# A change to a kernel

A Trainium2 kernel in raw Bass. Each change is traced through the code before it is run; then its result is given, and at the end why.

## The inputs

From the reference program:

~~~python
D_MODEL = 1024
BATCH = 1
SEQ = 512
DEPTH = 2
N_MIXERS = 2
N_NSA_LAYERS = (DEPTH + N_MIXERS - 1) // N_MIXERS
N_SSD_LAYERS = DEPTH // N_MIXERS
NSA_HEADS = 16
NSA_HEAD_DIM = 64
NSA_KV_GROUPS = 4
NSA_HEADS_PER_GROUP = NSA_HEADS // NSA_KV_GROUPS
COMP_BLOCK = 32
COMP_STRIDE = 16
COMP_HIDDEN = 256
SEL_BLOCK = 64
N_SELECT = 16
N_LOCAL_BLOCKS = 2
WINDOW = 512
N_BRANCHES = 3
WIN_Q_BLOCK = 128
SEL_Q_BLOCK = 16
NSA_Q_DIM = NSA_HEADS * NSA_HEAD_DIM
NSA_KV_DIM = NSA_KV_GROUPS * NSA_HEAD_DIM
NSA_PROJ_DIM = NSA_Q_DIM + 2 * N_BRANCHES * NSA_KV_DIM + NSA_HEADS * N_BRANCHES
SSD_EXPAND = 2
SSD_D_INNER = SSD_EXPAND * D_MODEL
SSD_HEAD_DIM = 64
SSD_HEADS = SSD_D_INNER // SSD_HEAD_DIM
SSD_GROUPS = 4
SSD_STATE = 128
SSD_CONV = 4
SSD_CHUNK = 128
SSD_CONV_DIM = SSD_D_INNER + 2 * SSD_GROUPS * SSD_STATE
SSD_PROJ_DIM = SSD_D_INNER + SSD_CONV_DIM + SSD_HEADS
FFN_HIDDEN = 2816
FFN_CONV = 3
RMS_EPS = 1e-6
NEG_INF = -1e30
SEL_FORCE = 1e9
DEPTH_2 = 1
CHUNK = 64
def setup_inputs(seed=0):
    out = dict(first_inputs(seed))
    for name, value in second_inputs(seed + 1).items():
        if name != "x":
            out[name + "_2"] = value
    return out
def setup_inputs(seed=0):
    import zlib
    import numpy as np
    out = dict(_drawn_inputs(seed))
    spreads = {}
    factors = {'ssd_conv_b': 3.601, 'ssd_d': 3.685, 'ada_b_2': 3.679, 'norm_gains_2': 8.0}
    for name, (base, spread) in spreads.items():
        noise = np.random.default_rng([zlib.crc32(name.encode()), seed]).standard_normal(out[name].shape)
        drawn = base * np.exp(spread * noise) if base else spread * noise
        out[name] = __import__('jax').numpy.asarray(drawn.astype(out[name].dtype))
    for name, factor in factors.items():
        out[name] = (out[name] * factor).astype(out[name].dtype)
    return out
~~~

## The kernel

This version passes the check below. Parts that the changes do not touch are left out, as marked.

~~~python
from contextlib import ExitStack
import numpy as np
import concourse.bass as bass
from concourse import mybir
F32 = mybir.dt.float32
F32R = mybir.dt.float32r
ALU = mybir.AluOpType
ACT = mybir.ActivationFunctionType
AX = mybir.AxisListType
P = 128
S = 512
NT = S // P
# ... lines 13 to 15 left out
KF = FH // P
# ... lines 17 to 20 left out
SH = 32
CH = 24
DT_AT = CH
NZ = 16
EPS = 1e-6
NEG = -1e30
QSCALE = HD ** -0.5
ADA_SLICE = 768
# ... lines 29 to 35 stand in the diff
SLOTS = 4
RAWS = 3
# ... lines 38 to 40 left out
PHASES = [
    ("NSA_IN", 21, WHOLE, LEAD), ("NSA_OUT", 8, WHOLE, LEAD), ("UP1", 44, WHOLE, LEAD), ("DOWN1", 8, THIRDS, 1),
    ("SSD_IN", 41, WHOLE, LEAD), ("SSD_OUT", 8, HALVES, 2), ("UP2", 44, WHOLE, LEAD), ("DOWN2", 8, THIRDS, 1),
    ("CONV_IN", 24, WHOLE, LEAD), ("CONV_OUT", 8, WHOLE, LEAD), ("UP3", 44, WHOLE, LEAD), ("DOWN3", 8, THIRDS, 1),
]
START, TILES, PARTS, FIRST = {}, {}, {}, {}
PANELS = []
# ... lines 48 to 63 left out
def panel(name, t, p=0):
    lead, parts = FIRST[name], len(PARTS[name])
    return START[name] + (p * lead + t if t < lead else t * parts + p)
# ... lines 67 to 78 left out
EV, MV = {}, {}
_n = 0
for _name, _k in [("NSA_IN", 17), ("UP1", 44), ("SSD_IN", 41), ("UP2", 44), ("CONV_IN", 24), ("UP3", 44)]:
    EV[_name] = _n
# ... lines 83 to 85 left out
    MV[_name] = _n
    _n += 8
(Q_NSA_PRE, Q_NSA_POST, Q_F1_PRE, Q_F1_POST, Q_SSD_PRE, Q_SSD_POST, Q_F2_PRE, Q_F2_POST,
 Q_CONV_PRE, Q_CONV_POST, Q_F3_PRE, Q_F3_POST) = range(12)
# ... lines 90 to 111 left out
USERS, TURN_AT, PACK_AT, SCORE_AT = [], {}, {}, {}
# ... lines 113 to 133 left out
def taken(c):
# ... lines 135 to 137 left out
class Chain:
# ... lines 139 to 144 left out
    def wait(self, value=None):
        self.eng.wait_ge(self.sem, self.n + self.off if value is None else value)
def build(nc, w8, w22, xT, params, heads, w_cmp, w_ada, out):
    with ExitStack() as ctx:
# ... lines 149 to 166 left out
        rstd_b = sb("rstd_b", [P, S])
        ssum = sb("ssum", [P, S])
        sqr = sb("sqr", [P, 2, S])
# ... lines 170 to 182 left out
        xhi = sb("xhi", [P, KD, S], F32R, at(0))
        xlo = sb("xlo", [P, KD, S], F32R, at(16))
        m_x = sb("m_x", [P, KD, S], F32, at(0))
        hid_hi = sb("hid_hi", [P, KF, S], F32R, at(32))
        hid_lo = sb("hid_lo", [P, KF, S], F32R, at(76))
        UP = 516
        upad = sb("upad", [P, 2, UP], F32, at(120))
        sg = sb("sg", [P, S], F32, at(124.125))
        hid = sb("hid", [P, S], F32, at(126.125))
        qb = sb("qb", [P, 8, S], F32, at(32))
        o_hi = sb("o_hi", [P, KD, S], F32R, at(32))
        o_lo = sb("o_lo", [P, KD, S], F32R, at(48))
# ... lines 195 to 223 left out
        yhi = sb("yhi", [P, NZ, S], F32R, at(48))
        ylo = sb("ylo", [P, NZ, S], F32R, at(16))
# ... lines 226 to 240 left out
        dw = sb("dw", [SH, 5, S], F32, at(102))
        cc = sb("cc", [P, KD, S], F32, at(32))
        cy = sb("cy", [P, KD, S], F32, at(48))
        yc_hi = sb("yc_hi", [P, KD, S], F32R, at(64))
        yc_lo = sb("yc_lo", [P, KD, S], F32R, at(80))
        m_conv = sb("m_conv", [P, KD, S], F32, at(96))
        cpad = sb("cpad", [P, UP], F32, at(112))
        cyt = sb("cyt", [P, 2, S], F32, at(115))
        bank = [ctx.enter_context(nc.psum_tensor(f"bank{k}", [P, 512], F32)) for k in range(8)]
# ... lines 250 to 256 left out
        s_lo = sem("weight_lo_made")
        s_pe = sem("panels_multiplied")
        s_ev = sem("in_tiles_taken")
        s_m = sem("out_tiles_taken")
# ... lines 261 to 271 left out
        s_last = sem("last_squares_made")
# ... lines 273 to 280 left out
        s_sg = sem("gates_silu")
        s_hid = sem("hidden_made")
# ... lines 283 to 295 left out
        s_sc = sem("scores_masked")
# ... lines 297 to 330 left out
        s_ein = sem("segments_made")
        s_ee = sem("segment_exps")
        s_xe = sem("spread_exps")
# ... lines 334 to 340 left out
        s_gb = sem("group_rstd_spread")
# ... lines 342 to 358 left out
        def out_done(eng, s):
            if s % 4 == 3:
                eng.wait_ge(s_xt, XT["NSA_OUT"] + s // 4 + 1)
            else:
                eng.wait_ge(s_ol, 3 * (s // 4) + s % 4 + 1)
        def turn_bank_free(eng, n):
            if n >= 2 and USERS[n - 2] == "turn":
                eng.wait_ge(s_tk, turns_to(n - 1))
            elif n >= 2:
                eng.wait_ge(s_csm, USERS[:n - 1].count("score"))
        def gates_of(t):
            at_ = 24 * (t // 4) + 3 * (t % 4)
# ... lines 371 to 376 stand in the diff
            def load(g):
                src, at_, off, nb = PANELS[g]
# ... lines 379 to 381 left out
                panel_of = w8[at_] if src == "w8" else w22[at_][:, off * P:(off + nb) * P]
                sp.dma_start(raw[g % RAWS][:, 0:nb * P], panel_of).then_inc(s_raw[g % RAWS], 16)
# ... lines 384 to 403 left out
        def _(pool):
# ... lines 405 to 426 left out
            def ada(half):
# ... lines 428 to 448 left out
            pool.wait_ge(s_pe, START["SSD_IN"] + 41)
# ... lines 450 to 458 left out
            for c in range(NT):
                tok = slice(c * P, (c + 1) * P)
                for g in range(4):
                    for u in (2 * g, 2 * g + 1) if c else ():
                        pool.wait_ge(s_xe, 8 * (c - 1) + u + 1)
# ... lines 464 to 478 left out
        def _(pe):
# ... lines 480 to 484 left out
            def stats_a(q):
                if q in ON_PE:
                    if q:
                        pe.wait_ge(s_ms, q)
                    for j in range(KD):
                        pe.wait_ge(s_sa, SQ_AT[q] + j + 1)
                        token_sums(sqr[:, j % 2, :], j == 0, j == KD - 1)                            .then_inc(s_pq if j < KD - 1 else s_stat, 1)
                    return
                if q in LAST:
                    pe.wait_ge(s_last, LAST[q])
                    token_sums(sqr[:, 0, :], False, True).then_inc(s_stat, 1)
                    return
                pe.wait_ge(s_sq, SUMMED[q])
                if q:
                    pe.wait_ge(s_ms, q)
                token_sums(ssum, True, True).then_inc(s_stat, 1)
# ... lines 501 to 506 left out
            def spread_ada(s):
                pe.wait_ge(s_ada_k, KD * (s + 1))
                if s:
                    pe.wait_ge(s_mod, s)
                for f in range(ADA_SLICE // P):
                    mm = pe.matmul(bank[6][:, 6 * s + f:6 * s + f + 1], ada_acc[:, s % 2, f * P:(f + 1) * P],
                                   ones[:, 0:1], start=True, stop=True)
                mm.then_inc(s_adap, 1)
            def product(bk, g, kb, k, last, hi, lo):
                w = g % SLOTS
                cols = slice(kb * P, (kb + 1) * P)
                pe.matmul(bk, whi[w][:, cols], hi[:, k, :], start=k == 0, stop=False)
                pe.matmul(bk, whi[w][:, cols], lo[:, k, :], start=False, stop=False)
# ... lines 520 to 534 stand in the diff
                            continue
                        pe.wait_ge(s_xt, XT[name] + off + kb + 1)
                        for t in range(lead):
                            if kb == 0:
                                pe.wait_ge(s_lo, panel(name, t, p) + 1)
                                if p == 0:
                                    bank_free(t)
                            mm = block_of(t, p, kb)
                            if kb == nb - 1:
# ... lines 544 to 556 stand in the diff
                                pe.wait_ge(s_sq, SUMMED[post])
# ... lines 558 to 563 stand in the diff
            pe.wait_ge(s_const, 1)
            for kb in range(KD):
                pe.wait_ge(s_xt, XT["NSA_IN"] + kb + 1)
                for c in range(3):
                    if kb == 0:
                        pe.wait_ge(s_lo, c + 1)
                    mm = product(psum_ap(c), c, kb, kb, kb == KD - 1, xhi, xlo)
                    if kb == KD - 1:
# ... lines 572 to 595 left out
            def compress_in(kv):
# ... lines 597 to 599 left out
                pe.wait_ge(s_ev, kv + 1)
# ... lines 601 to 609 left out
            pe.wait_ge(s_ev, taken(2))
            whole(GATES, 2)
            compress_in(1)
            pe.wait_ge(s_ev, taken(3))
# ... lines 614 to 621 left out
            pe.wait_ge(s_ev, taken(GATES))
# ... lines 623 to 634 left out
            pe.wait_ge(s_ev, taken(K_FIRST))
            whole(Q_FIRST, 3)
            whole(Q_FIRST + 1, 7)
            def scores(s):
                (t, qt), j = step_of(s), s // 16
                n = (qt + 1) * P
                if s % 4 == 0:
                    pe.wait_ge(s_ev, taken(Q_PANEL[t]))
                for r in range(2):
                    for a in range(2):
                        rows, g = slice(a * HD, (a + 1) * HD), 2 * r + a
                        if s:
                            pe.wait_ge(s_sc, 4 * (s - 1) + g + 1)
                        pe.matmul(bank[g][:, 0:n], qb[rows, t, qt * P:(qt + 1) * P], kb_[rows, r, j, 0:n],
                                  start=True, stop=True).then_inc(s_S, 1)
            def compressed_scores(t):
                pe.wait_ge(s_ev, taken(Q_PANEL[t]))
# ... lines 652 to 659 left out
            def turn(s, unit):
                qt, n = step_of(s)[1], TURN_AT[s] + unit
                turn_bank_free(pe, n)
                for k, g in enumerate(turned_units(s)[unit]):
                    pe.wait_ge(s_P, 4 * s + g + 1)
                    for kb in range(qt + 1):
                        at_ = (k * (qt + 1) + kb) * P
# ... lines 667 to 694 left out
            def filler(i):
                for c, kb in FILLER.get(i, ()):
                    if kb == 0:
                        pe.wait_ge(s_lo, c + 1)
                        pe.wait_ge(s_ev, taken(c - 1))
# ... lines 700 to 707 stand in the diff
                    pe.wait_ge(s_gelu, 4)
                    compressed_scores(0)
                if i + 2 < STEPS:
                    scores(i + 2)
                units = turned_units(i) if 0 <= i < STEPS else []
# ... lines 713 to 715 left out
                if i >= STEPS - 1:
                    for kb in range(3):
                        out_ahead(3 * (i - STEPS + 1) + kb)
# ... lines 719 to 721 left out
                    turn_compressed(i // 4)
                if i >= 0 and after_step(i) is not None:
# ... lines 724 to 737 stand in the diff
                for r in range(2):
                    mm = pe.transpose(bank[5][:, (2 * t + r) * SH:(2 * t + r + 1) * SH],
                                      dtt[:, r, t * P:(t + 1) * P], ident[0:SH, 0:SH])
# ... lines 741 to 743 left out
            pe.wait_ge(s_ev, EV["UP2"])
# ... lines 745 to 750 left out
            def turn_x(c, k):
                if c and k < 2:
                    pe.wait_ge(s_ein, 8 * c - 1 + k)
                    if c > 1:
                        pe.wait_ge(s_xe, 8 * (c - 1) - 1 + k)
# ... lines 756 to 767 left out
            def spread(G):
# ... lines 769 to 774 left out
                for v in range(2):
# ... lines 776 to 778 left out
                    if U >= 2:
                        pe.wait_ge(s_ein, U - 1)
                    if c and U - 8 >= 2:
                        pe.wait_ge(s_xe, U - 8 - 1)
# ... lines 783 to 849 left out
                    group_sums(G - 2)
            group_sums(4 * NT - 2)
# ... lines 852 to 881 stand in the diff
        def _(act):
            chain = Chain(act, s_act)
            def weight_hi(g):
                if g >= TOTAL:
                    return
                n = PANELS[g][3] * P
                act.wait_ge(s_raw[g % RAWS], 16 * (g // RAWS + 1))
                if g >= SLOTS:
                    act.wait_ge(s_pe, g - SLOTS + 1)
                act.activation(whi[g % SLOTS][:, 0:n], raw[g % RAWS][:, 0:n], ACT.Copy).then_inc(s_hi, 1)
# ... lines 892 to 894 left out
            def stats_keep(q):
                act.wait_ge(s_bc, q + 1)
                act.activation(rstd_b[:, :], bc_ps[:, :], ACT.Copy).then_inc(s_rb, 1)
            def square(src, j, used, used_at):
                if j >= 2:
                    act.wait_ge(used, used_at + j - 1)
                act.activation(sqr[:, j % 2, :], src, ACT.Square).then_inc(s_sa, 1)
            def project_out(name, m, q):
                n, parts = TILES[name], PARTS[name]
                chain(act.activation(small[:, 12:13], par[:, 0:1], ACT.Square))
                chain.wait()
                chain(act.activation(small[:, 13:14], small[:, 12:13], ACT.Sqrt))
                def panel_done(t, p):
# ... lines 908 to 920 stand in the diff
            def operands(name, gain, updated, squared, added):
                for j in range(KD):
                    if updated is not None:
                        act.wait_ge(s_h, updated + j + 1)
                    act.activation(xhi[:, j, :], h[:, j, :], ACT.Copy, scale=gain(j)).then_inc(s_xh, 1)
                weight_hi(START[name] + SLOTS - 1)
                for j in range(KD):
                    square(h[:, j, :], j, s_pa, added)
            def ffn_up(name, layer, hidden_before, q):
                st, ev = START[name], EV[name]
                def first_tap(c):
                    k = layer * 44 + c
                    act.wait_ge(s_ev, ev + c + 1)
                    act.activation(tmp[:, c % 2, :], upad[:, c % 2, 2:2 + S], ACT.Identity,
                                   scale=col("ffn_w", 3 * k + 2), bias=col("ffn_b", k)).then_inc(s_tap, 1)
                def post(c):
                    t = c // 2
                    if c % 2 == 0:
                        act.wait_ge(s_cg, layer * KF + t + 1)
                        act.activation(sg[:, :], tmp[:, 0, :], ACT.Silu).then_inc(s_sg, 1)
# ... lines 941 to 952 stand in the diff
            for j in range(KD):
                act.dma_start(h[:, j, :], xT[:, j, :]).then_inc(s_x[j], 16)
            act.wait_ge(s_gain, 16)
            for g in range(3):
                weight_hi(g)
                for j in ((0,), (1, 2), (3, 4, 5, 6, 7))[g]:
                    act.wait_ge(s_x[j], 16)
                    act.activation(xhi[:, j, :], h[:, j, :], ACT.Copy, scale=col("gains", j)).then_inc(s_xh, 1)
# ... lines 961 to 967 left out
            act.activation(csil[:, 0:1], csil[:, 0:1], ACT.Copy).then_inc(s_csil, 1)
# ... lines 969 to 975 left out
            for kv, dup in enumerate((dk, dv)):
                act.wait_ge(s_ev, taken(2 * kv + 1))
# ... lines 978 to 997 left out
            act.wait_ge(s_ev, taken(GATES))
# ... lines 999 to 1012 left out
            def keep_turned(s):
# ... lines 1014 to 1016 left out
                for u, gs in enumerate(turned_units(s)):
                    at_ = TURN_AT[s] + u
                    act.wait_ge(s_T, turns_to(at_ + 1))
# ... lines 1020 to 1022 left out
                if s % 4 == 0:
                    t, at_ = s // 4, PACK_AT[s // 4]
                    act.wait_ge(s_T, turns_to(at_ + 1))
                    if t >= 2:
                        act.wait_ge(s_pv, 4 * (t - 1))
                    act.activation(ptc[:, t % 2, :, :].rearrange("p a q -> p (a q)"), turn_bank(at_)[:, 0:2 * P],
                                   ACT.Copy).then_inc(s_tk, 1)
# ... lines 1030 to 1051 left out
            st = START["SSD_IN"]
            def ssd_tap(c):
                act.wait_ge(s_ev, EV["SSD_IN"] + c + 1)
# ... lines 1055 to 1058 left out
            def ssd_silu(c):
                if c > DT_AT:
                    act.wait_ge(s_ev, EV["SSD_IN"] + c + 1)
# ... lines 1062 to 1065 left out
                act.activation(dst, cacc[:, c % 2, :], ACT.Silu).then_inc(s_cv, 1)
            def softplus(part):
                if part == 0:
                    act.wait_ge(s_dt, 1)
                    act.activation(dw[:, 1, :], dw[:, 0, :], ACT.Abs).then_inc(s_dta, 1)
                    act.wait_ge(s_dta, 1)
                    act.activation(dw[:, 1, :], dw[:, 1, :], ACT.Exp, scale=-1.0).then_inc(s_dta, 1)
                    act.activation(hpar[:, 2:3], hpar[:, 1:2], ACT.Exp).then_inc(s_dta, 1)
# ... lines 1074 to 1085 stand in the diff
                elif c == DT_AT:
                    ssd_silu(c - 1)
# ... lines 1088 to 1092 left out
            def group_square(G):
# ... lines 1094 to 1097 left out
                act.activation(tmp[:, 1, :].rearrange("p (r l) -> p r l", r=4),
                               zb[:, 4 * g:4 * g + 4, c * P:(c + 1) * P], ACT.Square).then_inc(s_gq, 1)
            for G in range(4 * NT):
# ... lines 1101 to 1104 left out
                act.activation(cbuf[:, G % 2, :], bank[6][:, 0:P], ACT.Copy).then_inc(s_cbk, 1)
                for v in range(2):
                    U = 2 * G + v
                    act.wait_ge(s_ein, U + 1)
                    if c:
                        if U - 8 >= 4:
                            act.wait_ge(s_y, U - 3)
                        act.activation(xbuf[:, U % 4, :], bank[v][:, :], ACT.Exp).then_inc(s_xe, 1)
# ... lines 1113 to 1125 left out
            for j in range(NZ):
                act.wait_ge(s_hid, KF + j + 1)
                act.activation(yhi[:, j, :], zb[:, j, :], ACT.Copy).then_inc(s_xh, 1)
# ... lines 1129 to 1143 left out
            st = START["CONV_IN"]
            for c in range(24):
                weight_hi(st + c + SLOTS)
                if c >= 16:
                    act.wait_ge(s_hid, 2 * KF + NZ + KD + c - 16 + 1)
                    act.activation(yc_hi[:, c - 16, :], cyt[:, c % 2, :], ACT.Copy).then_inc(s_xh, 1)
            project_out("CONV_OUT", m_conv, Q_CONV_POST)
            modulated("UP3", Q_F3_PRE, 32, 3, 2 * KF + NZ + 2 * KD)
            base_t = 2 * KF + NZ + 3 * KD
            for c in range(44):
                if c % 2 == 0:
# ... lines 1155 to 1161 stand in the diff
                    act.wait_ge(s_hid, base_t + c // 2 + 1)
                    act.activation(hid_hi[:, c // 2, :], hid[:, :], ACT.Copy).then_inc(s_xh, 1)
            project_out("DOWN3", m_x, Q_F3_POST)
# ... lines 1165 to 1169 left out
        def _(dve):
            chain = Chain(dve, s_dve)
            def weight_lo(g):
                if g >= TOTAL:
                    return
                n = PANELS[g][3] * P
                dve.wait_ge(s_hi, g + 1)
                dve.tensor_tensor(wlo[g % SLOTS][:, 0:n], raw[g % RAWS][:, 0:n],
                                  whi[g % SLOTS][:, 0:n].bitcast(F32), ALU.subtract).then_inc(s_lo, 1)
# ... lines 1179 to 1195 left out
            def square_sums(squared, added):
                for j in range(1, KD):
# ... lines 1198 to 1201 left out
                    dve.tensor_tensor(ssum[:, :], first, sqr[:, j % 2, :], ALU.add).then_inc(s_pa, 1)
# ... lines 1203 to 1217 left out
            def keep_modulation(s):
                dve.wait_ge(s_adap, s + 1)
                dve.tensor_copy(mod[:, 6 * s:6 * s + 6], bank[6][:, 6 * s:6 * s + 6]).then_inc(s_mod, 1)
                if s % ADA_HALF < ADA_HALF - 1:
                    return
                f = s // ADA_HALF
                half = mod[:, 24 * f:24 * f + 24]
                dve.wait_ge(s_mod, s + 1)
                chain(dve.tensor_tensor(half, half, par[:, COL["ada_b"] + 24 * f:COL["ada_b"] + 24 * f + 24], ALU.add))
                chain.wait()
                g2 = par[:, COL["gains2"]:COL["gains2"] + 32].rearrange("p (a k) -> p a k", a=4)
                md = mod[:, :].rearrange("p (a k) -> p a k", a=6)
                chain(dve.tensor_scalar(gmod[:, 2 * f, :], md[:, 3 * f + 1, :], 1.0, None, ALU.add))
                chain(dve.tensor_tensor(gmod[:, 2 * f + 1, :], md[:, 3 * f + 2, :], g2[:, 2 * f + 1, :], ALU.mult))
                chain.wait()
                chain(dve.tensor_tensor(gmod[:, 2 * f, :], gmod[:, 2 * f, :], g2[:, 2 * f, :], ALU.mult))
                chain.wait()
            def project_out(name, m, q, ada=None):
                n, parts, mv = TILES[name], PARTS[name], MV[name]
                def panel_done(t, p):
                    g = panel(name, t, p)
                    if t == n - 1 and p == len(parts) - 1:
                        stats(q, D)
# ... lines 1241 to 1248 stand in the diff
                    mt = m[:, t, :]
                    if t == 0:
# ... lines 1251 to 1262 left out
            def ffn_up(name, layer, xt_at, tile_at, q):
                st, ev = START[name], EV[name]
                def lo_of(c):
                    t = c // 2
                    dve.wait_ge(s_xh, xt_at + t + 1)
                    dve.tensor_tensor(hid_lo[:, t, :], hid[:, :], hid_hi[:, t, :].bitcast(F32), ALU.subtract)\
# ... lines 1269 to 1275 stand in the diff
                    k = layer * 44 + c
                    dve.wait_ge(s_tap, layer * (44 + CH) + c + 1)
                    chain(dve.scalar_tensor_tensor(out=tmp[:, v, :], in0=upad[:, v, 1:1 + S],
# ... lines 1279 to 1281 left out
                    ins = dve.scalar_tensor_tensor(out=tmp[:, v, :], in0=upad[:, v, 0:S],
# ... lines 1283 to 1288 left out
                    else:
                        chain(ins)
# ... lines 1291 to 1307 stand in the diff
            for g in range(3):
                weight_lo(g)
                for j in ((0,), (1, 2), (3, 4, 5, 6, 7))[g]:
                    operand_lo("NSA_IN", j, lambda k: col("gains", k))
            weight_lo(3)
# ... lines 1313 to 1318 left out
            def nsa_take(c, b):
# ... lines 1320 to 1328 left out
                dve.tensor_tensor(dst, bank[b][0:rows, :], rstd_b[0:rows, :], ALU.mult).then_inc(s_ev, 1)
# ... lines 1330 to 1372 left out
            def masked(s):
# ... lines 1374 to 1376 left out
                for g in range(4):
                    dve.wait_ge(s_S, 4 * s + g + 1)
                    dve.tensor_tensor_reduce(pbuf[:, s % 3, g, 0:n], bank[g][:, 0:n], mbig[:, S - n:S], 1.0,
                                             -3e38, ALU.add, ALU.max, stat[:, b, g:g + 1]).then_inc(s_sc, 1)
                dve.wait_ge(s_sc, 4 * s + 4)
                dve.tensor_scalar(stat[:, b, 4:8], stat[:, b, 0:4], -QSCALE, None, ALU.mult).then_inc(s_nb, 1)
            def scaled(s):
# ... lines 1384 to 1388 left out
                at_ = 24 * (t // 4) + 3 * (t % 4) + 1
# ... lines 1390 to 1427 left out
            def out_low(s):
                if s % 4 == 3:
                    dve.wait_ge(s_xh, XT["NSA_OUT"] + s // 4 + 1)
# ... lines 1431 to 1464 left out
            st, ev = START["SSD_IN"], EV["SSD_IN"]
            chain(dve.memset(spad[:, 0:3], 0.0))
            chain.wait()
            def ssd_evacuate(c):
                dve.wait_ge(s_pe, st + c + 1)
                if c > DT_AT:
                    dve.wait_ge(s_cv, max(DT_AT, c - 2))
# ... lines 1472 to 1478 stand in the diff
                    ins = dve.scalar_tensor_tensor(
                        out=cacc[:, c % 2, :], in0=spad[:, tap:tap + S], scalar=col("ssd_w", 4 * c + tap),
# ... lines 1481 to 1487 left out
            def softplus(part):
                if part == 0:
                    dve.wait_ge(s_ev, ev + DT_AT + 1)
                    chain(dve.tensor_scalar(dw[:, 4, :], dw[:, 0, :], hpar[:, 0:1], None, ALU.add))
                    chain.wait()
                    dve.tensor_copy(dw[:, 0, :], dw[:, 4, :]).then_inc(s_dt, 1)
                elif part == 1:
                    dve.wait_ge(s_dta, 3)
                    dve.tensor_scalar(dw[:, 2, :], dw[:, 1, :], 1.0, None, ALU.add).then_inc(s_dt, 1)
                    dve.wait_ge(s_dt, 2)
                    chain(dve.tensor_scalar(dw[:, 4, :], dw[:, 2, :], 1.0, 1e-30, ALU.subtract, ALU.max))
                elif part == 2:
# ... lines 1500 to 1502 left out
                    dve.tensor_tensor(dw[:, 4, :], dw[:, 4, :], dw[:, 1, :], ALU.mult).then_inc(s_dt, 1)
                else:
# ... lines 1505 to 1507 left out
                    chain(dve.tensor_scalar(dw[:, 2, :], dw[:, 2, :], 1.0, None, ALU.is_equal))
                    chain.wait()
                    dve.tensor_tensor(dw[:, 2, :], dw[:, 2, :], dw[:, 1, :], ALU.mult).then_inc(s_dt, 1)
                    dve.wait_ge(s_dt, 4)
                    dve.tensor_tensor(dw[:, 3, :], dw[:, 3, :], dw[:, 2, :], ALU.add).then_inc(s_dt, 1)
                    dve.wait_ge(s_dt, 5)
                    dve.scalar_tensor_tensor(out=dtt[:, 0, :], in0=dw[:, 0, :], scalar=0.0, in1=dw[:, 3, :],
                                             op0=ALU.max, op1=ALU.add).then_inc(s_dt, 1)
# ... lines 1516 to 1533 stand in the diff
                elif c < DT_AT + 5:
                    softplus(c - DT_AT - 1)
            dve.wait_ge(s_dtp, 1)
            dve.tensor_copy(dtk[:, :, :, :].rearrange("p t r h -> p (t r h)"), bank[5][:, 0:NT * 2 * SH])\
# ... lines 1538 to 1555 left out
            def segments(G):
                c, g = G // 4, G % 4
                for v in range(2):
# ... lines 1559 to 1567 left out
                    ins.then_inc(s_ein, 1)
# ... lines 1569 to 1629 left out
            def y_lo(j):
                dve.wait_ge(s_xh, XT["SSD_OUT"] + j + 1)
                dve.tensor_tensor(ylo[:, j, :], zb[:, j, :], yhi[:, j, :].bitcast(F32), ALU.subtract)\
                    .then_inc(s_xt, 1)
            for j in range(NZ):
# ... lines 1635 to 1641 stand in the diff
            y_lo(NZ - 1)
            project_out("SSD_OUT", m_x, Q_SSD_POST)
            update_ahead(Q_SSD_POST, m_x, lambda j: col("gains", 40 + j), "UP2", lambda j: col("gains", 48 + j),
                         3 * KD, 3 * (KD - 1))
            chain(dve.memset(upad[:, :, 0:2], 0.0))
            chain.wait()
            ffn_up("UP2", 1, XT["DOWN2"], KF, Q_F2_PRE)
# ... lines 1649 to 1671 left out
            st, ev = START["CONV_IN"], EV["CONV_IN"]
            def conv_low(t):
                dve.wait_ge(s_xh, XT["CONV_OUT"] + t + 1)
                dve.tensor_tensor(yc_lo[:, t, :], cyt[:, t % 2, :], yc_hi[:, t, :].bitcast(F32), ALU.subtract)\
                    .then_inc(s_xt, 1)
            for c in range(24):
# ... lines 1678 to 1688 stand in the diff
                        chain.wait()
                        chain(dve.scalar_tensor_tensor(out=cy[:, t, :], in0=cpad[:, tap:tap + S],
                                                       scalar=col("cw", 3 * t + tap), in1=cy[:, t, :],
                                                       op0=ALU.mult, op1=ALU.add))
                else:
# ... lines 1694 to 1700 stand in the diff
                    if t:
                        conv_low(t - 1)
                weight_lo(st + c + SLOTS)
            conv_low(7)
            project_out("CONV_OUT", m_conv, Q_CONV_POST)
            update(Q_CONV_POST, m_conv, lambda j: gmod[:, 1, j:j + 1])
            modulated(Q_F3_PRE, 1, "UP3")
            st, ev = START["UP3"], EV["UP3"]
            weight_lo(st + SLOTS - 1)
            def low3(t):
                dve.wait_ge(s_xh, XT["DOWN3"] + 1 + t)
                dve.tensor_tensor(hid_lo[:, t, :], hid[:, :], hid_hi[:, t, :].bitcast(F32), ALU.subtract)\
                    .then_inc(s_xt, 1)
            for c in range(44):
                if c % 2 == 0:
                    if c:
                        low3(c // 2 - 1)
                    dve.wait_ge(s_sg, 2 * KF + c // 2 + 1)
                    dve.tensor_copy(small[:, 28:29], rt[:, 0:1]).then_inc(s_ev, 1)
                else:
# ... lines 1721 to 1727 stand in the diff
                weight_lo(st + c + SLOTS)
            low3(21)
            project_out("DOWN3", m_x, Q_F3_POST)
            update(Q_F3_POST, m_x, lambda j: gmod[:, 3, j:j + 1])
# ... lines 1732 to 1798 left out
~~~

## The check

Each version is built for the chip and then run in the instruction-level simulator with its race detector on. The run must end, and the outputs must be finite and agree with the reference within bounds. A version can fail by a data race, a semaphore race, a deadlock, NaN or inf, wrong values, a read of memory that it has not written, or a refusal by the build. The simulator fills memory that was never written with NaN and refuses most reads of bytes that still belong to an earlier tile. The race detector takes semaphore waits and drains, with what follows from them, as order. Queue order serves between TensorE's matmuls and transposes, except in the row-tile case below; on another engine it does not order a compute instruction's write after an earlier compute instruction's read, whatever the distance. It also counts as data races, when nothing orders them, two engines on one PSUM bank and 32-partition quadrant, reads included; two matmuls from different row tiles of one tiling mode into one bank and quadrant; and two Pool instructions in which different Q7 cores both read or both write the same 16 partitions, the cores being counted from each operand's start partition. A wait on an engine's compute instruction covers its earlier compute instructions. Most reads of SBUF or PSUM bytes last written under another tensor's name are refused, padding included.

## Change 1, to the kernel above

~~~diff
--- before.py
+++ after.py
@@ -29,7 +29,9 @@
 ADA_SLICES = 6 * D // ADA_SLICE
 ADA_HALF = ADA_SLICES // 2
 ADA_RING = 3
-ADA_TILES = (3, 5, 6, 7)
+ADA_TILES = {(3, 0): 0, (5, 0): 1, (6, 0): 2, (7, 2): 3}
+IN_RING = (0, 1, 2, 3, 6, 7)
+OUT_RING = (2, 3, 0, 1)
 STEPS = 32
 QT_ORDER = (3, 2, 0, 1)
 LEAD = 3
@@ -371,6 +373,16 @@
             return slice(at_, at_ + 13, 12)
         def psum_ap(t):
             return bank[t][:, :]
+        def in_bank(c):
+            return bank[IN_RING[c % 6]]
+        def out_bank(t):
+            return bank[OUT_RING[t % 4]]
+        def in_ring_left(name, n):
+            last = {IN_RING[c % 6]: c for c in range(n)}
+            return [[(s_ev, EV[name] + last[OUT_RING[t]] + 1)] for t in range(4)]
+        def out_ring_left(name):
+            last = {OUT_RING[t % 4]: t for t in range(8)}
+            return [[(s_m, MV[name] + last[IN_RING[t]] + 1)] for t in range(4)] + [[], []]
         @block.sync
         def _(sp):
             sp.dma_start(par[:, 0:64], params[:, 0:64]).then_inc(s_gain, 16)
@@ -520,15 +532,17 @@
                 return pe.matmul(bk, wlo[w][:, cols], hi[:, k, :], start=False, stop=last)
             def gemm(name, hi, lo, taken, taken_at, q=None, freed=None, post=None, skip=0, only=None, ada=None):
                 lead, parts, n = FIRST[name], PARTS[name], TILES[name]
+                ring, at_ = (OUT_RING, out_bank) if name in MV else (IN_RING, in_bank)
                 def block_of(t, p, kb):
                     k = parts[p][0] + kb
-                    return product(psum_ap(t % 4), panel(name, t, p), kb, k,
+                    return product(at_(t)[:, :], panel(name, t, p), kb, k,
                                    k == parts[-1][0] + parts[-1][1] - 1, hi, lo)
                 def bank_free(t):
-                    if t >= 4:
-                        pe.wait_ge(taken, taken_at + t - 3)
-                    elif freed is not None:
-                        pe.wait_ge(freed[0], freed[1] + t)
+                    if t >= len(ring):
+                        pe.wait_ge(taken, taken_at + t - len(ring) + 1)
+                    else:
+                        for sem_, value in freed[t]:
+                            pe.wait_ge(sem_, value)
                 for p, (off, nb) in enumerate(parts):
                     for kb in range(nb):
                         if off + kb < skip or (only is not None and off + kb >= only):
@@ -544,13 +558,11 @@
                                 mm.then_inc(s_pe, 1)
                 if only is not None:
                     return
-                if q is not None:
-                    stats_a(q)
                 for t in range(lead, n):
-                    if ada is not None and t in ADA_TILES:
-                        spread_ada(ada + ADA_TILES.index(t))
                     bank_free(t)
                     for p, (off, nb) in enumerate(parts):
+                        if ada is not None and (t, p) in ADA_TILES:
+                            spread_ada(ada + ADA_TILES[t, p])
                         pe.wait_ge(s_lo, panel(name, t, p) + 1)
                         for kb in range(nb):
                             if post is not None and t == n - 1 and p == len(parts) - 1 and kb == nb // 2:
@@ -558,6 +570,8 @@
                                 pe.wait_ge(s_ms, post)
                                 token_sums(ssum, True, False)
                             if q is not None and t == lead and kb == nb // 2:
+                                stats_a(q)
+                            if q is not None and t == lead + 1 and kb == nb // 2:
                                 stats_b(q)
                             mm = block_of(t, p, kb)
                         mm.then_inc(s_pe, 1)
@@ -700,8 +714,9 @@
                     mm = product(psum_ap(7), c, kb, kb, kb == KD - 1, xhi, xlo)
                     if kb == KD - 1:
                         mm.then_inc(s_pe, 1)
+            scores_left = [[(s_sc, 4 * (STEPS - 1) + OUT_RING[t] + 1)] for t in range(4)]
             def out_ahead(kb):
-                gemm("NSA_OUT", o_hi, o_lo, s_m, MV["NSA_OUT"], skip=kb, only=kb + 1, freed=(s_sc, 4 * STEPS - 3))
+                gemm("NSA_OUT", o_hi, o_lo, s_m, MV["NSA_OUT"], skip=kb, only=kb + 1, freed=scores_left)
             pe.wait_ge(s_kv, 1)
             for i in range(-2, STEPS + 1):
                 if i == -2:
@@ -724,14 +739,15 @@
                     compressed_scores(after_step(i))
                 if i >= 1:
                     pv(i - 1)
-            gemm("NSA_OUT", o_hi, o_lo, s_m, MV["NSA_OUT"], post=Q_NSA_POST, skip=6)
+            gemm("NSA_OUT", o_hi, o_lo, s_m, MV["NSA_OUT"], post=Q_NSA_POST, skip=6,
+                 freed=scores_left)
             stats_a(Q_NSA_POST)
             stats_b(Q_NSA_POST)
-            gemm("UP1", xhi, xlo, s_ev, EV["UP1"], Q_F1_PRE, freed=(s_m, MV["NSA_OUT"] + 5))
-            gemm("DOWN1", hid_hi, hid_lo, s_m, MV["DOWN1"], freed=(s_ev, EV["UP1"] + 41), post=Q_F1_POST, ada=0)
+            gemm("UP1", xhi, xlo, s_ev, EV["UP1"], Q_F1_PRE, freed=out_ring_left("NSA_OUT"))
+            gemm("DOWN1", hid_hi, hid_lo, s_m, MV["DOWN1"], freed=in_ring_left("UP1", 44), post=Q_F1_POST, ada=0)
             stats_a(Q_F1_POST)
             stats_b(Q_F1_POST)
-            gemm("SSD_IN", xhi, xlo, s_ev, EV["SSD_IN"], Q_SSD_PRE, freed=(s_m, MV["DOWN1"] + 5))
+            gemm("SSD_IN", xhi, xlo, s_ev, EV["SSD_IN"], Q_SSD_PRE, freed=out_ring_left("DOWN1"))
             pe.wait_ge(s_dt, 8)
             pe.wait_ge(s_rb, KEPT[Q_SSD_PRE])
             for t in range(NT):
@@ -852,30 +868,32 @@
             group_sums(4 * NT - 1)
             pe.wait_ge(s_gn, 2)
             pe.wait_ge(s_yk, 4 * NT)
+            pe.wait_ge(s_ein, 8 * NT)
+            pe.wait_ge(s_xe, 8 * (NT - 1))
             for g in range(4):
                 for t in range(NT):
-                    mm = pe.matmul(bank[2 + g if g < 3 else 6][:, t * P:(t + 1) * P],
+                    mm = pe.matmul(bank[(0, 1, 4, 6)[g]][:, t * P:(t + 1) * P],
                                    gst[:, 2, 4 * g + t:4 * g + t + 1].to_broadcast([P, P]), ident[:, :],
                                    start=True, stop=True)
                 mm.then_inc(s_gb, 1)
-            gemm("SSD_OUT", yhi, ylo, s_m, MV["SSD_OUT"], post=Q_SSD_POST)
+            gemm("SSD_OUT", yhi, ylo, s_m, MV["SSD_OUT"], post=Q_SSD_POST, freed=[[]] * 4)
             stats_a(Q_SSD_POST)
             stats_b(Q_SSD_POST)
-            gemm("UP2", xhi, xlo, s_ev, EV["UP2"], Q_F2_PRE, freed=(s_m, MV["SSD_OUT"] + 5))
-            gemm("DOWN2", hid_hi, hid_lo, s_m, MV["DOWN2"], freed=(s_ev, EV["UP2"] + 41), post=Q_F2_POST,
+            gemm("UP2", xhi, xlo, s_ev, EV["UP2"], Q_F2_PRE, freed=out_ring_left("SSD_OUT"))
+            gemm("DOWN2", hid_hi, hid_lo, s_m, MV["DOWN2"], freed=in_ring_left("UP2", 44), post=Q_F2_POST,
                  ada=ADA_HALF)
             stats_a(Q_F2_POST)
             stats_b(Q_F2_POST)
             stats_a(Q_CONV_PRE)
             stats_b(Q_CONV_PRE)
-            gemm("CONV_IN", xhi, xlo, s_ev, EV["CONV_IN"], freed=(s_m, MV["DOWN2"] + 5))
-            gemm("CONV_OUT", yc_hi, yc_lo, s_m, MV["CONV_OUT"], freed=(s_ev, EV["CONV_IN"] + 21), post=Q_CONV_POST)
+            gemm("CONV_IN", xhi, xlo, s_ev, EV["CONV_IN"], freed=out_ring_left("DOWN2"))
+            gemm("CONV_OUT", yc_hi, yc_lo, s_m, MV["CONV_OUT"], freed=in_ring_left("CONV_IN", 24), post=Q_CONV_POST)
             stats_a(Q_CONV_POST)
             stats_b(Q_CONV_POST)
             stats_a(Q_F3_PRE)
             stats_b(Q_F3_PRE)
-            gemm("UP3", xhi, xlo, s_ev, EV["UP3"], freed=(s_m, MV["CONV_OUT"] + 5))
-            gemm("DOWN3", hid_hi, hid_lo, s_m, MV["DOWN3"], freed=(s_ev, EV["UP3"] + 41), post=Q_F3_POST)
+            gemm("UP3", xhi, xlo, s_ev, EV["UP3"], freed=out_ring_left("CONV_OUT"))
+            gemm("DOWN3", hid_hi, hid_lo, s_m, MV["DOWN3"], freed=in_ring_left("UP3", 44), post=Q_F3_POST)
             stats_a(Q_F3_POST)
             stats_b(Q_F3_POST)
         @block.scalar
@@ -908,13 +926,13 @@
                     g = panel(name, t, p)
                     if t == n - 1 and p == len(parts) - 1:
                         act.wait_ge(s_pe, g + 1)
-                        act.activation(sqr[:, 0, :], psum_ap(t % 4), ACT.Square).then_inc(s_last, 1)
+                        act.activation(sqr[:, 0, :], out_bank(t)[:, :], ACT.Square).then_inc(s_last, 1)
                         stats_root(q)
-                        act.activation(m[:, t, :], psum_ap(t % 4), ACT.Copy).then_inc(s_m, 1)
+                        act.activation(m[:, t, :], out_bank(t)[:, :], ACT.Copy).then_inc(s_m, 1)
                         return
                     if p == len(parts) - 1:
                         act.wait_ge(s_pe, g + 1)
-                        act.activation(m[:, t, :], psum_ap(t % 4), ACT.Copy).then_inc(s_m, 1)
+                        act.activation(m[:, t, :], out_bank(t)[:, :], ACT.Copy).then_inc(s_m, 1)
                     weight_hi(g + SLOTS)
                 for g in range(START[name], last_of(name) + 1):
                     panel_done(*PLACE[g])
@@ -941,12 +959,15 @@
                     else:
                         act.wait_ge(s_hid, hidden_before + t + 1)
                         act.activation(hid_hi[:, t, :], hid[:, :], ACT.Copy).then_inc(s_xh, 1)
+                weight_hi(st + SLOTS)
+                weight_hi(st + SLOTS + 1)
                 stats_root(q)
-                weight_hi(st + SLOTS)
+                weight_hi(st + SLOTS + 2)
                 stats_keep(q)
                 first_tap(0)
                 for c in range(1, 44):
-                    weight_hi(st + c + SLOTS)
+                    if c > 2:
+                        weight_hi(st + c + SLOTS)
                     first_tap(c)
                     post(c - 1)
                 post(43)
@@ -1074,12 +1095,15 @@
                 elif part == 2:
                     act.wait_ge(s_dt, 2)
                     act.activation(dw[:, 3, :], dw[:, 2, :], ACT.Ln).then_inc(s_dta, 1)
+            weight_hi(st + SLOTS)
+            weight_hi(st + SLOTS + 1)
             stats_root(Q_SSD_PRE)
-            weight_hi(st + SLOTS)
+            weight_hi(st + SLOTS + 2)
             stats_keep(Q_SSD_PRE)
             ssd_tap(0)
             for c in range(1, 41):
-                weight_hi(st + c + SLOTS)
+                if c > 2:
+                    weight_hi(st + c + SLOTS)
                 if c < DT_AT:
                     ssd_tap(c)
                     ssd_silu(c - 1)
@@ -1155,7 +1179,7 @@
                     act.wait_ge(s_pe, START["UP3"] + c + 1)
                     if c >= 2:
                         act.wait_ge(s_hid, base_t + c // 2)
-                    act.activation(sg[:, :], psum_ap(c % 4), ACT.Silu).then_inc(s_sg, 1)
+                    act.activation(sg[:, :], in_bank(c)[:, :], ACT.Silu).then_inc(s_sg, 1)
                     weight_hi(START["UP3"] + c + SLOTS)
                 else:
                     weight_hi(START["UP3"] + c + SLOTS)
@@ -1241,8 +1265,10 @@
                         dve.wait_ge(s_m, mv + KD)
                         return
                     weight_lo(g + SLOTS)
-                    if ada is not None and p == 0 and t in ADA_TILES:
-                        keep_modulation(ada + ADA_TILES.index(t))
+                    if ada is not None and (t, p + 1) in ADA_TILES and p + 1 < len(parts):
+                        keep_modulation(ada + ADA_TILES[t, p + 1])
+                    elif ada is not None and (t, p) in ADA_TILES:
+                        keep_modulation(ada + ADA_TILES[t, p])
                     if p < len(parts) - 1:
                         return
                     dve.wait_ge(s_m, mv + t + 1)
@@ -1269,7 +1295,7 @@
                         .then_inc(s_xt, 1)
                 def evacuate(c):
                     dve.wait_ge(s_pe, st + c + 1)
-                    dve.tensor_tensor(upad[:, c % 2, 2:2 + S], psum_ap(c % 4), rstd_b[:, :], ALU.mult)\
+                    dve.tensor_tensor(upad[:, c % 2, 2:2 + S], in_bank(c)[:, :], rstd_b[:, :], ALU.mult)\
                         .then_inc(s_ev, 1)
                 def convolve(c):
                     v = c % 2
@@ -1291,17 +1317,19 @@
                         dve.wait_ge(s_sg, layer * KF + c // 2 + 1)
                         chain.wait()
                         dve.tensor_tensor(hid[:, :], sg[:, :], tmp[:, 1, :], ALU.mult).then_inc(s_hid, 1)
+                weight_lo(st + SLOTS)
+                weight_lo(st + SLOTS + 1)
                 stats(q, D)
-                weight_lo(st + SLOTS)
+                weight_lo(st + SLOTS + 2)
                 dve.wait_ge(s_rb, KEPT[q])
                 evacuate(0)
                 evacuate(1)
-                weight_lo(st + SLOTS + 1)
                 convolve(0)
                 convolve(1)
                 for c in range(2, 44):
                     evacuate(c)
-                    weight_lo(st + c + SLOTS)
+                    if c > 2:
+                        weight_lo(st + c + SLOTS)
                     convolve(c)
                 lo_of(42)
             dve.wait_ge(s_gain, 16)
@@ -1472,7 +1500,7 @@
                     out_ = cacc[:, c % 2, :]
                 else:
                     out_ = spad[:, 3:3 + S]
-                dve.tensor_tensor(out_, psum_ap(c % 4), rstd_b[:, :], ALU.mult).then_inc(s_ev, 1)
+                dve.tensor_tensor(out_, in_bank(c)[:, :], rstd_b[:, :], ALU.mult).then_inc(s_ev, 1)
             def ssd_convolve(c):
                 dve.wait_ge(s_tap, 44 + c + 1)
                 for tap in (2, 1, 0):
@@ -1516,18 +1544,20 @@
                     dve.tensor_scalar(hpar[:, 3:4], hpar[:, 2:3], -1.0, None, ALU.mult).then_inc(s_dt, 1)
                     dve.wait_ge(s_dt, 7)
                     dve.tensor_scalar(dtt[:, 1, :], dtt[:, 0, :], hpar[:, 3:4], None, ALU.mult).then_inc(s_dt, 1)
+            weight_lo(st + SLOTS)
+            weight_lo(st + SLOTS + 1)
             stats(Q_SSD_PRE, D)
-            weight_lo(st + SLOTS)
+            weight_lo(st + SLOTS + 2)
             dve.wait_ge(s_rb, KEPT[Q_SSD_PRE])
             for c in range(41):
                 if c == DT_AT:
                     dve.wait_ge(s_pe, st + c + 1)
-                    dve.tensor_tensor(dw[:, 0, :], bank[c % 4][0:SH, :], rstd_b[0:SH, :], ALU.mult)\
+                    dve.tensor_tensor(dw[:, 0, :], in_bank(c)[0:SH, :], rstd_b[0:SH, :], ALU.mult)\
                         .then_inc(s_ev, 1)
                     weight_lo(st + c + SLOTS)
                     continue
                 ssd_evacuate(c)
-                if c:
+                if c > 2:
                     weight_lo(st + c + SLOTS)
                 if c < DT_AT:
                     ssd_convolve(c)
@@ -1635,7 +1665,7 @@
                 g = j // 4
                 dve.wait_ge(s_gb, g + 1)
                 dve.scalar_tensor_tensor(out=zb[:, j, :], in0=zb[:, j, :], scalar=col("norm_w", j),
-                                         in1=bank[2 + g if g < 3 else 6][:, :], op0=ALU.mult, op1=ALU.mult)\
+                                         in1=bank[(0, 1, 4, 6)[g]][:, :], op0=ALU.mult, op1=ALU.mult)\
                     .then_inc(s_hid, 1)
                 if j:
                     y_lo(j - 1)
@@ -1678,11 +1708,11 @@
                 dve.wait_ge(s_pe, st + c + 1)
                 t = c % 8
                 if c < 8:
-                    dve.tensor_copy(cc[:, t, :], psum_ap(c % 4)).then_inc(s_ev, 1)
+                    dve.tensor_copy(cc[:, t, :], in_bank(c)[:, :]).then_inc(s_ev, 1)
                 elif c < 16:
                     dve.wait_ge(s_ev, ev + 8)
                     chain.wait()
-                    dve.tensor_tensor(cpad[:, 2:2 + S], psum_ap(c % 4), cc[:, t, :], ALU.mult).then_inc(s_ev, 1)
+                    dve.tensor_tensor(cpad[:, 2:2 + S], in_bank(c)[:, :], cc[:, t, :], ALU.mult).then_inc(s_ev, 1)
                     dve.wait_ge(s_ev, ev + c + 1)
                     chain(dve.tensor_scalar(cy[:, t, :], cpad[:, 2:2 + S], col("cw", 3 * t + 2), None, ALU.mult))
                     for tap in (1, 0):
@@ -1694,7 +1724,7 @@
                     chain.wait()
                     if t >= 2:
                         dve.wait_ge(s_xt, XT["CONV_OUT"] + t - 1)
-                    chain(dve.tensor_tensor(cyt[:, t % 2, :], psum_ap(c % 4), cy[:, t, :], ALU.mult))
+                    chain(dve.tensor_tensor(cyt[:, t % 2, :], in_bank(c)[:, :], cy[:, t, :], ALU.mult))
                     chain.wait()
                     dve.tensor_copy(small[:, 28:29], rt[:, 0:1]).then_inc(s_ev, 1)
                     dve.tensor_copy(small[:, 27:28], rt[:, 0:1]).then_inc(s_hid, 1)
@@ -1721,7 +1751,7 @@
                     dve.wait_ge(s_pe, st + c + 1)
                     if c > 1:
                         dve.wait_ge(s_xt, XT["DOWN3"] + c // 2)
-                    chain(dve.tensor_tensor(hid[:, :], psum_ap(c % 4), sg[:, :], ALU.mult))
+                    chain(dve.tensor_tensor(hid[:, :], in_bank(c)[:, :], sg[:, :], ALU.mult))
                     chain.wait()
                     dve.tensor_copy(small[:, 28:29], rt[:, 0:1]).then_inc(s_ev, 1)
                     dve.tensor_copy(small[:, 27:28], rt[:, 0:1]).then_inc(s_hid, 1)
~~~

### Trace

1. The hunks in order:
- Constants: `ADA_TILES` becomes a map from (tile, part) to slice. `IN_RING` is banks 0,1,2,3,6,7 and `OUT_RING` is banks 2,3,0,1.
- Helpers: `in_bank`, `out_bank`, `in_ring_left` (on `s_ev`), `out_ring_left` (on `s_m`).
- `gemm`: ring choice, reuse distance, `freed` lists, `stats_a` in the middle of tile `lead`, `stats_b` in the middle of `lead + 1`, and `spread_ada` (bank 6) inside the part loop.
- NSA_OUT: `scores_left` on `s_sc`.
- SSD tail: spreads go to banks 0,1,4,6 with waits on `s_ein` and `s_xe`. The later gemm calls get new `freed` lists.
- ACT and DVE: banks renamed, weight panels st+4 and st+5 placed before the statistics and st+6 after, and `keep_modulation` moved.

2. Ring reuse inside an IN gemm. Tile t waits for `taken_at + t - 6 + 1`. Tile 6 (bank 0) waits for count 1, which is tile 0 taken. Tile 23 (bank 7) waits for 18, which is tile 17, also bank 7. Tile 43 (bank 1) waits for 38, which is tile 37, bank 1. For OUT, tile 4 (bank 2) waits for `s_m` +1 and tile 7 (bank 1) for +4. The shown readers (`evacuate`, `ssd_evacuate`, the DT tile, the three CONV_IN forms, both UP3 forms, `project_out`) use the same functions. In UP3, ACT reads the even tiles, but DVE waits on `s_sg` before `s_ev`, so `s_ev` covers ACT's read.

3. Handover from IN to OUT. For 44 tiles the last users are bank 0: 42, bank 1: 43, bank 2: 38, bank 3: 39. OUT tiles 0 to 3 therefore wait for 39, 40, 43, 44. For CONV_IN's 24 tiles the last users are 18, 19, 20, 21, giving 21, 22, 19, 20. Each covers the last reader of its bank.

4. Handover from OUT to IN. The last users are bank 2: 4, bank 3: 5, bank 0: 6, bank 1: 7. IN tiles 0 to 3 wait for 7, 8, 5, 6. Tiles 4 and 5 (banks 6 and 7) have empty lists. Does tile 4 race `keep_modulation` reading bank 6? The lead tiles wait on `s_xt` for all eight k, and DVE makes those after the preceding projection, hence after `keep_modulation`. A wait on a DVE compute instruction covers the earlier ones. ACT's earlier reads are covered because the low parts wait on ACT's `s_xh`. The same chain orders UP1's first use of banks 6 and 7 after the NSA readers.

5. The reverse for bank 6: `spread_ada(0)` in DOWN1 follows UP1 tile 40 (40 % 6 = 4, bank 6). It sits at (3, 0), after `bank_free(3)`, which waits for `s_ev` +44. Tile 40 was taken by then. DOWN2 gives the same numbers. The slice matmuls use `start=True` in bank 6 only, so the open group of tile 7 in bank 1 keeps its bits. The Trainium skill's PSUM page confines that clearing to the bank and quadrants written.

6. Moving the last slice to (7, 2): would DVE skip it, since `panel_done(7, 2)` returns early? At (7, 1) the new first branch finds (7, 2) in the map with p + 1 = 2 < 3, so slice 3 is kept there. (3,0), (5,0) and (6,0) take the `elif`. At (7, 0) neither branch matches. DVE then waits for `s_adap` 4. PE finishes (7, 1), waits for the third `s_mod`, and issues the slice before waiting for panel (7, 2), which was prepared four panels earlier. No circle appears. The post sums come after that slice.

7. Weight counts in UP and SSD_IN. Old ACT order was root, st+4, keep, then c=1 gives st+5. Now st+4 and st+5 come first, st+6 after the root, c=1 and c=2 give none, and c=3 gives st+7. DVE has the same sequence: c=2 gives none, c=3 gives st+7. The last panels st+47 (UP) and st+44 (SSD_IN) are unchanged. At SSD `DT_AT` the DVE call is unconditional, with c=24, index st+28. No panel is repeated or skipped.

8. Can the moved statistics deadlock? ACT `weight_hi(st+4)` needs `s_pe` st+1 and st+5 needs st+2; both are lead tiles and need no statistics. PE tile 3 needs low panel st+3, made in the operand section. `stats_a` at kb=4 needs sums made before the new DVE waits. Tile 4 needs low panel st+4, now ahead of DVE `stats`. Only then does `stats_b` run, and tile 5 needs st+5, also ready. ACT st+6 waits for st+3, the last lead tile. `stats_keep` then releases evacuation. PE tile 6 needs st+6 low and tile 0 taken, both reachable. Tile 7 needs st+7, made at DVE c=3 after `evacuate(3)`, whose tile 3 is long complete. Raw and weight slots still have their `s_raw`, `s_hi` and `s_pe` waits.

9. Could the statistics share bank 6 or 7? The allocation of `bc_ps` and the `token_sums` bank are on lines left out. PE waits for `s_rb` of `Q_SSD_PRE` before writing bank 5's transposes. Nothing printed puts either in bank 7.

10. NSA_OUT ahead. Tiles 0, 1, 2 land in banks 2, 3, 0 and wait for `s_sc` 127, 128, 125. `masked(31)` increments 4*31+g+1 after reading bank g, so the values match. Tile 3, bank 1, waits for 126 in the final call. DVE reaches 128 independent of this gemm. `skip=6` leaves lead `bank_free` to kb=0, done in the ahead call.

11. SSD tail. Banks 0 and 1 receive group spreads. Their DVE segment reads total 2*16 = 32 = `8 * NT`, and their ACT exponentials run only for c ≥ 1, 24 = `8 * (NT - 1)`. The added waits equal the full totals, so neither waits for more than is counted nor passes early. SSD_OUT's lead tiles in banks 2 and 3 have empty lists, but the first `s_xt` needs DVE's `y_lo(0)` and ACT's `yhi`, both after the scan. Tiles 2 and 3 overwrite the spreads in banks 0 and 1 only after the lead tiles consumed all 16 k. `y_lo(15)` follows every DVE read of those spreads.

12. Buffers under moved timing. `ssum` is read by PE later, but the next writers follow the statistics chain. Removing weight calls at c=1 and 2 removes no wait that guards `tmp` or `upad`; `s_tap`, `s_cg` and `s_hid` remain. Operands keep their shapes and legal engines: fp32 PSUM for PE, ACT and DVE, none for Pool.

13. No fault follows from the printed lines. The riskiest new access is an IN tile in bank 6 beside the modulation columns; it is closed by `pe.wait_ge(s_xt, XT[name] + off + kb + 1)` one way and `s_ev` +44 the other. The remaining doubt is the unprinted statistics banks. The forecast is a pass.

Verdict before the run: it passes the check (chance of passing: 83 in 100).

### Result

The version passed the check. It also gave the right result on a Trainium2 chip.

## Why change 1 passed

A near version failed with a data race:

~~~text
PsumBankConflict: PSUM bank conflict (core 0): PE WRITE(bank2) and the earlier DVE READ(bank2) both use PSUM bank 2, partitions 0-31, and nothing orders them: the earlier instruction is DVE instruction #1479 and engine PE is only synchronized with DVE instructions through #1476.
[cut]
~~~

From that version to this one:

~~~diff
--- before.py
+++ after.py
@@ -869,7 +869,9 @@
             pe.wait_ge(s_gn, 2)
             pe.wait_ge(s_yk, 4 * NT)
+            pe.wait_ge(s_ein, 8 * NT)
+            pe.wait_ge(s_xe, 8 * (NT - 1))
             for g in range(4):
                 for t in range(NT):
-                    mm = pe.matmul(bank[2 + g if g < 3 else 6][:, t * P:(t + 1) * P],
+                    mm = pe.matmul(bank[(0, 1, 4, 6)[g]][:, t * P:(t + 1) * P],
                                    gst[:, 2, 4 * g + t:4 * g + t + 1].to_broadcast([P, P]), ident[:, :],
                                    start=True, stop=True)
@@ -1664,5 +1666,5 @@
                 dve.wait_ge(s_gb, g + 1)
                 dve.scalar_tensor_tensor(out=zb[:, j, :], in0=zb[:, j, :], scalar=col("norm_w", j),
-                                         in1=bank[2 + g if g < 3 else 6][:, :], op0=ALU.mult, op1=ALU.mult)\
+                                         in1=bank[(0, 1, 4, 6)[g]][:, :], op0=ALU.mult, op1=ALU.mult)\
                     .then_inc(s_hid, 1)
                 if j:
~~~

SSD_OUT starts with `freed=[[]] * 4`, so its lead tiles 0 and 1 enter banks 2 and 3 guarded only by the operand wait on `s_xt`. The first `s_xt` comes from `y_lo(0)`, which DVE issues after scaling j=0 and j=1. The scalings j=2 and j=3 still read group 0's spread, and those of groups 1 to 3 read theirs later.

The passing line is `bank[(0, 1, 4, 6)[g]]`, on both the PE write and the DVE read: no spread is left in banks 2 and 3. Banks 0 and 1 are rewritten by tiles 2 and 3, after the two lead tiles have consumed all 16 k. The last of these needs `y_lo(15)`, which follows every scaling. Before the spreads, `8 * NT` = 32 on `s_ein` and `8 * (NT - 1)` = 24 on `s_xe` cover DVE's segment instructions and ACT's exponential reads of those banks.

The near version put groups 0 and 1 in banks 2 and 3. Its message, PE write against DVE read of bank 2 with PE synchronized only through #1476, likely names SSD_OUT tile 0 against the scaling of j=2 or j=3. The deciding rule is in the check and the message: two engines on one bank and quadrant need an order. The Trainium skill's PSUM page calls such overlap a hardware error. The near version on a chip: not run.

The trace in hindsight. The forecast was right. Step 11 decided it: spreads in banks 0 and 1, lead tiles in 2 and 3, reuse only after `y_lo(15)`, with totals 32 and 24 that recount correctly. It did not spell out that `y_lo(0)` leaves j=2 and j=3 unread, which is what the near version hit, and step 13 ranked bank 6 as riskiest instead. Step 9 (statistics banks), the last sentence of step 4 (NSA readers) and "after the scan" in step 11 rested on left-out lines; the pass settles these for the checker.

To carry over. When a matmul ring is rotated and a start is left without a bank wait, list which banks its first tiles take, and check that the first operand semaphore covers every earlier read of those banks, not only the reads for the first operand.
